# A change to a kernel

A Trainium2 kernel in raw Bass. Each change is traced through the code before it is run; then its result is given, and at the end why.

## The inputs

From the reference program:

~~~python
D_MODEL = 2048
BATCH = 1
SEQ = 256
DEPTH = 1
CHUNK = 64
D_MIX = D_MODEL
D_A = D_MIX // 2
D_B = D_MIX // 4
D_C = D_MIX - D_A - D_B
CONV_A = 3
GMLP_BLOCK = 128
HEADS_B = 4
HEAD_DIM_B = D_B // HEADS_B
CONV_C = 31
D_IN = 3 * D_A + 2 * D_B + 2 * D_C
N_EXPERTS = 32
N_GROUPS = 8
EXPERTS_PER_GROUP = N_EXPERTS // N_GROUPS
TOP_K = 2
D_EXPERT = D_MODEL // 4
MOE_BLOCK = 256
LN_EPS = 1e-5
DEEPNORM_ALPHA = (2 * DEPTH) ** 0.25
DEEPNORM_BETA = (8 * DEPTH) ** -0.25
kernel_name = "hybrid_conv_gmlp_conformer_grouped_moe_deepnorm"
_drawn_inputs = setup_inputs
def setup_inputs(seed: int = 0) -> dict:
    key = jax.random.key(seed)
    ks = jax.random.split(key, 24)
    L, D, E, F = DEPTH, D_MODEL, N_EXPERTS, D_EXPERT
    nrm = lambda k, shape, scale: jax.random.normal(k, shape, jnp.float32) * scale
    return {
        "x": nrm(ks[0], (BATCH, SEQ, D), 1.0),
        "ln_in_g": 1.0 + nrm(ks[1], (D,), 0.02),
        "ln_in_b": nrm(ks[2], (D,), 0.02),
        "w_in": nrm(ks[3], (L, D, D_IN), D ** -0.5),
        "conv_a": nrm(ks[4], (L, CONV_A, D_A), CONV_A ** -0.5),
        "gate_ws": nrm(ks[5], (L, HEADS_B, GMLP_BLOCK, GMLP_BLOCK), GMLP_BLOCK ** -0.5),
        "gate_bs": 1.0 + nrm(ks[6], (L, HEADS_B, GMLP_BLOCK), 0.1),
        "ln_v_g": 1.0 + nrm(ks[7], (L, D_B), 0.02),
        "ln_v_b": nrm(ks[8], (L, D_B), 0.02),
        "conv_c": nrm(ks[9], (L, CONV_C, D_C), CONV_C ** -0.5),
        "conv_c_b": nrm(ks[10], (L, D_C), 0.02),
        "ln_c_g": 1.0 + nrm(ks[11], (L, D_C), 0.02),
        "ln_c_b": nrm(ks[12], (L, D_C), 0.02),
        "w_out": nrm(ks[13], (L, D_MIX, D), DEEPNORM_BETA * D_MIX ** -0.5),
        "ln1_g": 1.0 + nrm(ks[14], (L, D), 0.02),
        "ln1_b": nrm(ks[15], (L, D), 0.02),
        "w_router": nrm(ks[16], (D, E), D ** -0.5),
        "b_router": nrm(ks[17], (E,), 0.01),
        "w1": nrm(ks[18], (L, E, D, F), D ** -0.5),
        "w3": nrm(ks[19], (L, E, D, F), D ** -0.5),
        "w2": nrm(ks[20], (L, E, F, D), DEEPNORM_BETA * F ** -0.5),
        "ln2_g": 1.0 + nrm(ks[21], (L, D), 0.02),
        "ln2_b": nrm(ks[22], (L, D), 0.02),
    }
def setup_inputs(seed=0):
    import zlib
    import numpy as np
    out = dict(_drawn_inputs(seed))
    spreads = {}
    factors = {'ln_v_g': 8.0,
     'ln_v_b': 14.447,
     'conv_c_b': 3.38,
     'ln_c_g': 13.762,
     'ln_c_b': 8.0,
     'ln2_g': 7.641,
     'ln2_b': 7.818}
    for name, (base, spread) in spreads.items():
        noise = np.random.default_rng([zlib.crc32(name.encode()), seed]).standard_normal(out[name].shape)
        drawn = base * np.exp(spread * noise) if base else spread * noise
        out[name] = __import__('jax').numpy.asarray(drawn.astype(out[name].dtype))
    for name, factor in factors.items():
        out[name] = (out[name] * factor).astype(out[name].dtype)
    return out
~~~

## The kernel

This version passes the check below. Parts that the changes do not touch are left out, as marked.

~~~python
from contextlib import ExitStack
import concourse.bass as bass
from concourse import mybir
P = 128
F32 = mybir.dt.float32
F32R = mybir.dt.float32r
I32 = mybir.dt.int32
ALU = mybir.AluOpType
ACT = mybir.ActivationFunctionType
AX_X = mybir.AxisListType.X
EPS = 1e-5
ALPHA = 2.0 ** 0.25
FAR = 1e30
def hybrid_layer(nc, x, ln_in_g, ln_in_b, w_in, conv_a, gate_ws, gate_bs, ln_v_g, ln_v_b,
                 conv_c, conv_c_b, ln_c_g, ln_c_b, w_out, ln1_g, ln1_b, w_router, b_router,
                 w1, w3, w2, ln2_g, ln2_b, out):
    _, SEQ, D = x.shape
    TT = SEQ // P
    KT = D // P
    TAPS_A, D_A = conv_a.shape[1:]
    TAPS_C, D_C = conv_c.shape[1:]
# ... lines 22 to 27 left out
    CW = 512
    CT = CW // P
    NG, GE = 8, 4
    CAP = 64
    BLOCKS = SEQ // CAP
# ... lines 33 to 40 left out
    HALF = KT // 2
    SPLIT_FILLS = 32
    COMBINED = (4, 2)
# ... lines 44 to 47 left out
    PAD_A, PAD_C = TAPS_A - 1, TAPS_C - 1
    assert TT == 2 and BLK == P and D_A == 2 * CW and D_B == D_C == CW and HEADS == CT
    assert TWO * STEP_UNITS % SLOTS == 0 and PAIRS % TWO == 0
    UNIT = 4
    UNITS = KT // UNIT
    U_LEN = UNIT * CW
    UNIT_FLOATS = 2 * U_LEN
    assert UNIT_FLOATS == HALF * CW == TT * D
    N_UNITS = N_MIX * UNITS
    SPLITS = 3
    PRODUCTS = ((0, 0), (0, 1), (1, 0))
    GROUPS = KT // 4
# ... lines 60 to 66 left out
    assert len(in_cols) == N_IN
    with ExitStack() as ctx:
        def sb(name, shape, dt=F32):
            return ctx.enter_context(nc.sbuf_tensor(name, shape, dt))
        def sem(name):
            return ctx.enter_context(nc.semaphore(name))
        def aligned():
            return (nc.sbuf_base + 31) // 32 * 32
        ring_at = aligned()
# ... lines 76 to 79 left out
        c_at = aligned()
        area_c = sb("area_c", [P, KT, SEQ])
        d_at = aligned()
        area_d = sb("area_d", [P, KT, SEQ])
        area_g = sb("area_g", [P, 2, D])
        psum = ctx.enter_context(nc.psum_tensor("psum", [P, 8, CW], F32))
        raw_bytes = 4 * 2 * UNIT_FLOATS
        w_high = [nc.alloc_sbuf_tensor_at(f"w_high{b}", [P, UNIT, CW], F32R, offset=ring_at + raw_bytes + 4 * U_LEN * b)
# ... lines 88 to 95 stand in the diff
            return ring[:, u // 2, (u % 2) * U_LEN:(u % 2 + 1) * U_LEN].rearrange("p (k c) -> p k c", k=UNIT)
        flat_a = area_a[:].rearrange("p t d -> p (t d)")
        flat_g = area_g[:].rearrange("p t d -> p (t d)")
        def quarter(flat, n):
            return flat[:, n * CT * SEQ:(n + 1) * CT * SEQ]
        plain = quarter(flat_a, 0).rearrange("p (c s) -> p c s", c=CT)
        sigm = quarter(flat_a, 1).rearrange("p (c s) -> p c s", c=CT)
        work = quarter(flat_a, 2).rearrange("p (c s) -> p c s", c=CT)
        v_rows = quarter(flat_a, 3).rearrange("p (k c) -> p k c", k=2)
        u_cm = quarter(flat_g, 0).rearrange("p (c s) -> p c s", c=CT)
        v_tm = quarter(flat_g, 1).rearrange("p (t c) -> p t c", t=TT)
        yc = quarter(flat_g, 2).rearrange("p (c s) -> p c s", c=CT)
# ... lines 108 to 110 left out
        for parts, width in ((CT, PAD_C + SEQ), (CT, PAD_A + SEQ), (1, CW), (CT, ROWS), (HEADS, BLK), (HEADS, BLK),
# ... lines 112 to 114 left out
        assert at <= UNIT_FLOATS
        glu, gated_x, rows_all, chan, ws_raw, ws_t, ln_all = smalls
        tile_sums = glu
        ln_rows = ln_all[0:2 * KT, 0, :]
        rows = rows_all[0:ROWS, 0, :]
        ln_chan = sb("ln_chan", [P, 4, KT])
        gain = sb("gain", [P, 2, KT])
# ... lines 122 to 124 left out
        before = sb("before", [P, P])
# ... lines 126 to 134 left out
        c_rstd = sb("c_rstd", [P, 2, SEQ])
# ... lines 136 to 141 left out
        flat_d = area_d[:].rearrange("p k s -> p (k s)")
        y_sb = flat_d[:, 0:NC * CW].rearrange("p (b d) -> p b d", b=NC)
        y_high, y_low = (nc.alloc_sbuf_tensor_at(f"y_{name}", [P, 2, CW], F32R, offset=d_at + 4 * 2 * CW * i)
                         for i, name in enumerate(("high", "low")))
# ... lines 146 to 149 left out
        router_w = sb("router_w", [P, 2 * KT * E])
        w_rt, w_scaled = (router_w[:, n * KT * E:(n + 1) * KT * E].rearrange("p (k e) -> p k e", k=KT)
# ... lines 152 to 158 left out
        gathered = area_c[:].rearrange("p k s -> p (k s)")[:, 0:KT * P].rearrange("p (k s) -> p k s", k=KT)
        hidden_t_2 = area_c[:].rearrange("p k s -> p (k s)")[:, KT * P:KT * P + CW].rearrange("p (f s) -> p f s", f=FT)
        one_hot_t_2 = nc.alloc_sbuf_tensor_at("one_hot_t_2", [P, TT, P], F32R, offset=c_at + 4 * (KT * P + CW))
# ... lines 162 to 177 left out
        in_high, in_low = sem("in_high_ready"), sem("in_low_ready")
        consts = sem("consts_ready")
        units_done = sem("units_done")
        experts_done = sem("expert_units_done")
        drained = [sem(f"psum_drained{i}") for i in range(3)]
        extra_ready, extra_drained = sem("extra_ready"), sem("extra_drained")
        dve_step = sem("dve_step")
        var_ready, root_ready = sem("var_ready"), sem("root_ready")
        scale_ready, normed, stats_done = sem("norm_scale_ready"), sem("normed"), sem("stats_done")
        h0_ready, vn_ready, conv_c_step = sem("h0_ready"), sem("vn_ready"), sem("conv_c_step")
        z_ready, z_used, y_b_done = sem("z_ready"), sem("z_used"), sem("y_b_done")
# ... lines 189 to 194 stand in the diff
        tile0_done, part_ready, part_kept = sem("first_tile_products_done"), sem("logit_part_ready"), sem("logit_part_kept")
        normed_late = sem("second_half_normed")
        w_sums_ready, rows_summed, rows_kept = sem("w_sums_ready"), sem("rows_summed"), sem("rows_kept")
        r_turned, r_kept, logits_fixed = sem("sums_turned"), sem("sums_kept"), sem("logits_fixed")
        logits_ready, probs_ready, picks_ready, ranks_ready = (
            sem(n) for n in ("logits_ready", "probs_ready", "picks_ready", "ranks_ready"))
        flag_ready = sem("flag_ready")
# ... lines 202 to 212 left out
        def slot_of(m):
            assert m not in HELD
# ... lines 215 to 218 left out
            return 16 * sum(2 if i < SPLIT_FILLS else 1
                            for i in range(m + 1) if i not in HELD and slot_of(i) == slot_of(m))
        SPREAD_BANK = 6
        def quarter_of(m, r):
            if m == HELD[1]:
                return flat_a[:, r * D:(r + 1) * D]
            if m == HELD[0]:
# ... lines 226 to 233 stand in the diff
            return row.partition_broadcast(P)
        def group_of(g, t):
            half, r = divmod(g, 2)
            rows_of = area_a[:, t, half * D // 2:(half + 1) * D // 2].rearrange("p (s k) -> p k s", s=P)
            return (area_b[:, t, g * CW:(g + 1) * CW].rearrange("p (k s) -> p k s", k=UNIT),
                    rows_of[:, r * UNIT:(r + 1) * UNIT])
        block = ctx.enter_context(nc.Block())
        @block.sync
        def _(sp):
            for t in range(TT):
                sp.dma_start(area_a[:, t, :], x[0, t * P:(t + 1) * P, :]).then_inc(s_x[t], 16)
                if t == 0:
                    for r, src in enumerate((ln_in_g, ln_in_b)):
                        sp.dma_start(ln_rows[r * KT:(r + 1) * KT, :],
# ... lines 248 to 269 left out
            def load_quarter(m, r):
                sp.dma_start(quarter_of(m, r), half_matrix(m % STEP_UNITS, m // STEP_UNITS)[:, r * D:(r + 1) * D]).then_inc(
                    held_loaded[HELD.index(m)] if m in HELD else loaded[slot_of(m)], 16)
            ahead = {UNITS * N_IN + 4 + i: at for i, at in enumerate(((2, 0), (2, 1), (7, 1), (0, 0), (0, 1), (1, 0), (1, 1)))}
            for u in range(N_UNITS):
# ... lines 275 to 279 left out
                if u >= UNITS:
                    sp.wait_ge(units_done, u - UNITS + 1)
                sp.dma_start(raw_unit(u), src.rearrange("(q k p) c -> q p k c", q=UNITS, p=P)[q]).then_inc(
                    raw_loaded[q], 16)
                if u == UNITS * (N_IN + 2) - 1:
                    load_norm_rows()
                    sp.wait_ge(y_b_done, 1)
                    sp.wait_ge(yc_done, CT)
                    sp.wait_ge(drained[0], 4)
                if u in ahead:
                    load_quarter(*ahead[u])
                if u == UNITS - 1:
# ... lines 292 to 295 left out
                    for r, src in enumerate((ln1_g[0], ln1_b[0])):
                        sp.dma_start(ln_rows[r * KT:(r + 1) * KT, :], src.rearrange("(k p) -> k p", p=P)).then_inc(s_ln, 16)
# ... lines 298 to 308 left out
            for freed, quarters in ((UNITS - 3, ((3, 0),)), (UNITS - 2, ((3, 1), (6, 0), (6, 1))),
                                    (UNITS - 1, ((4, 0), (5, 0))), (UNITS, ((4, 1), (5, 1), (7, 0), (HELD[0], 0), (HELD[0], 1)))):
                sp.wait_ge(units_done, N_UNITS - UNITS + freed)
# ... lines 312 to 379 left out
            for t in range(TT):
                for h in range(2):
                    sp.wait_ge(y_out, 2 * t + h + 1)
                    cols = slice(h * D // 2, (h + 1) * D // 2)
# ... lines 384 to 386 left out
        def _(pool):
# ... lines 388 to 399 left out
            nc.gpsimd.memset(gated_x[:, :, 0:PAD_A], 0.0).then_inc(consts, 1)
            pool.wait_ge(consts, 8)
            nc.gpsimd.memset(ws_t[P // 2:P, :, 0:BLK // 2], 0.0).then_inc(consts, 1)
            def input_low(k):
                pool.wait_ge(in_high, TT * k + 1)
                tiles = slice(4 * k, 4 * k + 4)
                nc.gpsimd.tensor_tensor(in_part[1][:, tiles, 0:P], area_d[:, tiles, 0:P],
                                        in_part[0][:, tiles, 0:P].bitcast(F32), ALU.subtract).then_inc(in_low_pool, 1)
# ... lines 408 to 411 left out
            nc.gpsimd.tensor_scalar(rows_1, rows_1, ALPHA, None, ALU.mult).then_inc(rows_scaled, 1)
        CONSTS = 9
        @block.tensor
        def _(pe):
            pe.wait_ge(consts, CONSTS)
            def turn_rows(ready, t):
                for g in range(KT // 4):
# ... lines 419 to 426 left out
            pe.transpose(psum[:, 7, 0:2 * KT], ln_rows, ident[0:2 * KT, 0:2 * KT]).then_inc(ln_turned, 1)
            def keep_clock(n, bank):
                for _ in range(n):
                    pe.matmul(psum[:, bank, 0:2 * TT * CAP], ones[:], slot_no[:].rearrange("p t s -> p (t s)"),
                              start=True, stop=True)
            keep_clock(5, 4)
            turn_rows(normed, 0)
            pe.wait_ge(ln_chan_ready, 1)
            turn_rows(normed, 1)
            pe.wait_ge(h_cm_ready[0], 1)
            keep_clock(4, 0)
            def unit(u):
# ... lines 439 to 448 stand in the diff
                    if n == 0:
                        pe.wait_ge(in_high, TT * (q + 1))
                        pe.wait_ge(in_low_pool, q + 1)
                        pe.wait_ge(in_low, q + 1)
                    for k in range(UNIT):
                        kk = UNIT * q + k
                        for c in range(CT):
                            for a, b in PRODUCTS:
                                mm = pe.matmul(o[:, c, :], w[a][:, k, c * P:(c + 1) * P], in_part[b][:, kk, :],
                                               start=kk == 0 and a + b == 0 and c % 2 == 0,
                                               stop=kk == KT - 1 and a == 1, skip_group_check=True)
                    mm.then_inc(units_done, 1)
                    if q in after:
                        after[q]()
            def tokens(n, after=()):
                after = dict(after)
                if n >= 3:
                    pe.wait_ge(drained[n % 3], n // 3)
                o = chunk_psum(n)
                for q in range(UNITS):
                    w = unit(UNITS * n + q)
                    if n == N_IN:
                        pe.wait_ge(in_high, TT * KT // 4 + (1 if q == 0 else UNITS))
                        pe.wait_ge(in_low, GROUPS + (1 if q == 0 else UNITS))
                    by_tile = n >= N_IN and q == UNITS - 1
                    order = [(k, t) for k in range(UNIT) for t in range(TT)]
                    if by_tile:
                        order.sort(key=lambda at: at[1])
                    for k, t in order:
                        kk = UNIT * q + k
                        for a, b in PRODUCTS:
                            mm = pe.matmul(o[:, t, :], in_part[a][:, kk, t * P:(t + 1) * P], w[b][:, k, :],
                                           start=kk == 0 and a + b == 0, stop=kk == KT - 1 and a == 1)
                        if by_tile and (k, t) == (UNIT - 1, 0):
                            mm.then_inc(tile0_done, 1)
                    mm.then_inc(units_done, 1)
                    for job, c in after.get(q, ()):
# ... lines 486 to 488 left out
            for c in range(CT):
# ... lines 490 to 492 left out
            pe.transpose(psum[:, 6, CT * ROWS:CT * ROWS + 2 * KT], ln_rows,
                         ident[0:2 * KT, 0:2 * KT]).then_inc(extra_ready, 1)
            pe.wait_ge(s_ws, 16)
            for h in range(HEADS):
                mm = pe.transpose(psum[:, 7, h * P:(h + 1) * P], ws_raw[:, h, :], ident[:])
            mm.then_inc(extra_ready, 1)
            channels(1)
            tokens(2)
# ... lines 501 to 507 stand in the diff
                                   start=True, stop=True)
            mm.then_inc(z_ready, 1)
            channels(5)
# ... lines 511 to 517 stand in the diff
                pe.wait_ge(c_sq, 1)
                pe.matmul(psum[:, 7, 0:SEQ], mean_w[:], tile_sums[:, 2, 0:SEQ], start=True, stop=True).then_inc(c_var, 1)
            channels(8, {0: mean_c, 2: variance_c})
            channels(9)
            pe.wait_ge(w_sums_ready, 1)
            pe.matmul(psum[:, 6, 0:2 * E], ones[:], w_sums.rearrange("p r e -> p (r e)"),
                      start=True, stop=True).then_inc(rows_summed, 1)
            def turn_sums(c):
# ... lines 526 to 531 left out
                for t in range(TT):
                    if t == 0:
                        pe.wait_ge(first_sums, c + 1)
                    else:
                        if c == NC - 1:
                            fold_part()
                        pe.wait_ge(drained[n % 3], n // 3 + 1)
                    for j in range(CT):
# ... lines 540 to 542 left out
            def logits_part(c):
                if c == 0:
                    pe.wait_ge(drained[2], 4)
                pe.wait_ge(r_kept, TT * (c + 1))
                for j in range(CT):
                    mm = pe.matmul(psum[j * E:(j + 1) * E, 4, 0:SEQ], w_scaled[:, CT * c + j, :],
                                   area_d[:, CT * c + j, :], start=c == 0, stop=c == NC - 2, skip_group_check=True)
                if c == NC - 2:
                    mm.then_inc(part_ready, 1)
            def fold_part():
                pe.wait_ge(part_kept, 1)
                for t in range(TT):
                    pe.matmul(psum[:, 5, t * E:(t + 1) * E], logit_part[:, t * P:(t + 1) * P], fold[:],
                              start=t == 0, stop=False, skip_group_check=True)
            def logits_rest():
                for t in range(TT):
                    pe.wait_ge(r_kept, TT * (NC - 1) + t + 1)
                    for k in range(KT - CT, KT):
                        mm = pe.matmul(psum[:, 5, t * E:(t + 1) * E], area_d[:, k, t * P:(t + 1) * P],
                                       w_scaled[:, k, :], start=False, stop=k == KT - 1, skip_group_check=True)
# ... lines 563 to 582 left out
            pe.matmul(psum[:, 1, 0:2 * E], before[:], picks, start=True, stop=False, skip_group_check=True)
            pe.matmul(psum[:, 1, 2 * E:3 * E], ones[:], picks[:, 0:E], start=False, stop=False, skip_group_check=True)
            pe.matmul(psum[:, 1, E:3 * E], ones[:], picks, start=False, stop=True,
                      skip_group_check=True).then_inc(ranks_ready, 1)
# ... lines 587 to 593 left out
            def arrived(m):
                pair = (m // 2 * 2, m // 2 * 2 + 1)
                if m % 2 == 0:
                    for n in pair:
                        if n in HELD:
                            pe.wait_ge(held_loaded[HELD.index(n)], 16 * 2)
                        else:
                            pe.wait_ge(loaded[slot_of(n)], arrivals(n))
                elif LATE <= m < LATE + 6:
# ... lines 603 to 611 left out
            def combine(it, c):
# ... lines 613 to 617 left out
                for t in range(TT):
                    bank = COMBINED[c % 2] + t
                    pe.matmul(psum[:, bank, :], one_hot_t[:, t, :], y_high[:, c % 2, :], start=True, stop=False)
                    mm = pe.matmul(psum[:, bank, :], one_hot_t[:, t, :], y_low[:, c % 2, :], start=False, stop=True)
                mm.then_inc(comb_ready, 1)
            def combine_apart(it, c):
# ... lines 624 to 628 left out
                for t in range(TT):
                    bank = 2 * (c % 2) + t
                    pe.matmul(psum[:, bank, :], one_hot_t_2[:, t, :], y_high[:, c % 2, :], start=True, stop=False)
                    mm = pe.matmul(psum[:, bank, :], one_hot_t_2[:, t, :], y_low[:, c % 2, :], start=False, stop=True)
# ... lines 633 to 640 left out
            def unit_products(it, s, halves_of, behind, first=False, row=None, units=range(2 * UNITS)):
                for j in units:
# ... lines 643 to 645 left out
                    for k in range(UNIT):
                        kk = UNIT * (j % UNITS) + k
                        for i in range(2):
                            mm = pe.matmul(psum[i * CAP:(i + 1) * CAP, j // UNITS, :],
                                           gathered[:, kk, i * CAP:(i + 1) * CAP], w[i][:, k, :],
# ... lines 651 to 791 left out
        def _(act):
# ... lines 793 to 795 left out
            def normalise_tile(t):
                act.wait_ge(scale_ready, t + 1)
                for h in range(2):
                    cols = slice(h * D // 2, (h + 1) * D // 2)
                    act.activation(area_b[:, t, cols], area_a[:, t, cols], ACT.Identity,
                                   scale=rstd[:, t, 2:3], bias=rstd[:, t, 3:4]).then_inc(normed, 1)
            def normalise_group(g):
                for t in range(TT):
                    dst, src = group_of(g, t)
                    act.activation(dst, src, ACT.Identity,
# ... lines 806 to 808 left out
            def high(u):
                act.wait_ge(raw_loaded[u % UNITS], 16 * (u // UNITS + 1))
                if u >= SPLITS:
                    act.wait_ge(units_done, u - SPLITS + 1)
                act.activation(w_high[u % SPLITS][:], raw_unit(u), ACT.Copy).then_inc(high_ready, 1)
            def input_plain(g):
                t, k = divmod(4 * g, KT)
                act.wait_ge(extra_ready, g + 1)
                for j in range(4):
                    ins = act.activation(area_d[:, k + j, t * P:(t + 1) * P], psum[:, g, j * P:(j + 1) * P],
# ... lines 819 to 821 left out
            def input_high(g):
                t, k = divmod(4 * g, KT)
                e, n = brought[g]
                act.wait_ge(h_cm_ready[e], n + 1)
                at = slice(k, k + 4), slice(t * P, (t + 1) * P)
                act.activation(in_part[0][:, at[0], at[1]], area_d[:, at[0], at[1]], ACT.Copy).then_inc(in_high, 1)
            root(1, slice(0, 1))
            normalise_tile(0)
            act.wait_ge(ln_turned, 1)
            act.activation(ln_chan[:, 0:2], psum[:, 7, 0:2 * KT].rearrange("p (r k) -> p r k", r=2),
                           ACT.Copy).then_inc(ln_chan_ready, 1)
            act.wait_ge(ln_chan_ready, 1)
            root(2, slice(1, 2))
            normalise_tile(1)
            input_high(0)
            high(0)
            input_high(4)
            for q in range(1, GROUPS):
# ... lines 840 to 842 left out
                if q < SPLITS:
                    high(q)
# ... lines 845 to 849 left out
            def keep_small():
                act.wait_ge(extra_ready, TT * KT // 4 + 1)
                act.activation(chan[:], psum[:, 6, 0:CT * ROWS].rearrange("p (c r) -> p c r", c=CT),
                               ACT.Copy).then_inc(extra_drained, 1)
                act.activation(ln_chan[:, 2:4], psum[:, 6, CT * ROWS:CT * ROWS + 2 * KT].rearrange(
                    "p (r k) -> p r k", r=2), ACT.Copy).then_inc(extra_drained, 1)
                act.wait_ge(extra_ready, TT * KT // 4 + 2)
                wsp = psum[:, 7, :].rearrange("p (h i) -> p h i", h=HEADS)
                act.activation(ws_t[0:P // 2], wsp[0:P // 2], ACT.Copy)
                act.activation(ws_t[P // 2:P, :, BLK // 2:], wsp[P // 2:P, :, BLK // 2:],
                               ACT.Copy).then_inc(extra_drained, 1)
            def after_chunk(n):
                act.wait_ge(units_done, UNITS * (n + 1))
                if n == 0:
# ... lines 864 to 876 stand in the diff
                for c in range(CT):
                    act.activation(area_d[:, 12 + c, :], yc[:, c, :], ACT.Silu,
                                   scale=chan[:, c, TAPS_C + 1:TAPS_C + 2],
                                   bias=chan[:, c, TAPS_C + 2:TAPS_C + 3]).then_inc(yc_done, 1)
            def output_high(q):
                act.wait_ge(units_done, UNITS * (N_IN - 1) + q + 1)
                if q == 0:
                    act.wait_ge(drained[0], 3)
                elif q == 1:
                    act.wait_ge(drained[0], 4)
                elif q == 2:
                    act.wait_ge(y_b_done, 1)
                else:
                    act.wait_ge(yc_done, CT)
                rows_q = slice(4 * q, 4 * q + 4)
                act.activation(in_part[0][:, rows_q, :], area_d[:, rows_q, :], ACT.Copy).then_inc(in_high, 1)
            def keep_sums(c):
                for t in range(TT):
                    act.wait_ge(r_turned, TT * c + t + 1)
                    act.activation(area_d[:, CT * c:CT * (c + 1), t * P:(t + 1) * P],
                                   psum[:, 6 + t, :].rearrange("p (j s) -> p j s", j=CT),
                                   ACT.Copy).then_inc(r_kept, 1)
            for u in range(1, N_UNITS):
                if u >= SPLITS:
                    high(u)
# ... lines 902 to 905 left out
                if u == 4 * UNITS:
                    root(3, slice(0, TT))
# ... lines 908 to 917 left out
                if u == UNITS * N_IN + 2:
                    act.wait_ge(rows_summed, 1)
                    act.activation(logit_rows, psum[:, 6, 0:2 * E].rearrange("p (r e) -> p r e", r=2),
                                   ACT.Copy).then_inc(rows_kept, 1)
# ... lines 922 to 930 left out
            act.activation(logit_part, psum[:, 4, 0:SEQ], ACT.Copy).then_inc(part_kept, 1)
            keep_sums(3)
            root(4, slice(0, TT))
# ... lines 934 to 946 left out
            def keep_y_high(it, c, close=False):
# ... lines 948 to 950 left out
                act.activation(y_high[:, c % 2, :], psum[:, 4 + c, :], ACT.Copy).then_inc(y_high_ready, 1)
            def keep_slot_gates(it):
                act.wait_ge(slot_gates_ready, it + 1)
                act.activation(slot_gate[0:CAP], psum[0:CAP, 3, 0:1], ACT.Copy)
                act.activation(slot_gate[CAP:P], psum[CAP:P, 3, 1:2], ACT.Copy).then_inc(slot_gates_kept, 1)
            def keep_turned(it, hidden_to, one_hot_to):
                act.wait_ge(ht_ready, it + 1)
                act.activation(hidden_to, psum[:, 0, :].rearrange("p (f s) -> p f s", f=FT),
                               ACT.Copy).then_inc(ht_drained, 1)
                act.wait_ge(gt_ready, it + 1)
                act.activation(one_hot_to[:], psum[:, 1, 0:TT * P].rearrange("p (t s) -> p t s", t=TT),
                               ACT.Copy).then_inc(gt_drained, 1)
# ... lines 963 to 976 left out
            def last_step():
# ... lines 978 to 984 left out
                for c in range(NC):
                    keep_y_high(it - 1, c)
                    if c == 1:
                        act.wait_ge(gt_ready, PAIRS)
                        act.activation(one_hot_t_2[:], halves(psum[:, 0, 0:TT * P]), ACT.Copy).then_inc(gt_drained, 1)
                act.wait_ge(half_turned, 1)
                act.activation(hidden_t_2[:, 0:FT // 2], halves(psum[:, 0, 0:FT // 2 * P]), ACT.Copy).then_inc(half_kept, 1)
                act.wait_ge(ht_ready, PAIRS)
                act.activation(hidden_t_2[:, FT // 2:FT], halves(psum[:, 1, 0:FT // 2 * P]),
                               ACT.Copy).then_inc(ht_drained, 1)
# ... lines 995 to 1012 left out
            root(5, slice(0, TT))
        @block.vector
        def _(dve):
            v = nc.vector
            steps = [0]
            def link(ins):
                steps[0] += 1
                ins.then_inc(dve_step, 1)
                dve.wait_ge(dve_step, steps[0])
            def variance(t):
                v.tensor_scalar(rstd[:, t, 0], mv[:, t, 1], EPS, None, ALU.add).then_inc(var_ready, 1)
# ... lines 1024 to 1026 left out
            def norm_scale(n, one):
                inverse_root(n, one)
                v.scalar_tensor_tensor(out=rstd[:, one, 3], in0=mv[:, one, 0], scalar=-1.0, in1=rstd[:, one, 2],
                                       op0=ALU.mult, op1=ALU.mult).then_inc(scale_ready, one.stop - one.start)
            def scale_shift(t, h):
                dve.wait_ge(s_g, 32)
                cols = slice(h * D // 2, (h + 1) * D // 2)
                dst = area_b[:, t, cols]
                dve.wait_ge(normed, 2 * t + h + 1)
                link(v.tensor_tensor(dst, dst, area_g[:, 0, cols], ALU.mult))
                v.tensor_tensor(dst, dst, area_g[:, 1, cols], ALU.add).then_inc(h0_ready, 1)
            for t in range(TT):
                dve.wait_ge(s_x[t], 16)
                for c in range(NC):
                    link(v.bn_stats(stats[:, t, c, :], area_a[:, t, c * CW:(c + 1) * CW]))
                    if t == 1 and c == 0:
                        norm_scale(1, slice(0, 1))
                link(v.bn_aggr(mv[:, t, :], stats[:, t]))
                variance(slice(t, t + 1))
            norm_scale(2, slice(1, 2))
            dve.wait_ge(ln_chan_ready, 1)
            def input_low(q):
                tiles = slice(4 * q, 4 * q + 4)
                dve.wait_ge(in_high, TT * (q + 1))
                v.tensor_tensor(in_part[1][:, tiles, P:SEQ], area_d[:, tiles, P:SEQ],
                                in_part[0][:, tiles, P:SEQ].bitcast(F32), ALU.subtract).then_inc(in_low, 1)
            def input_plain(g):
                t, k = divmod(4 * g, KT)
                dve.wait_ge(extra_ready, g + 1)
                for j in range(4):
                    ins = v.tensor_scalar(area_d[:, k + j, t * P:(t + 1) * P],
                                          psum[:, g, j * P:(j + 1) * P], ln_chan[:, 0, k + j:k + j + 1],
                                          ln_chan[:, 1, k + j:k + j + 1], ALU.mult, ALU.add)
                ins.then_inc(h_cm_ready[0], 1)
            def low(u):
                dve.wait_ge(high_ready, u + 1)
                v.tensor_tensor(w_low[u % UNITS][:], raw_unit(u), w_high[u % SPLITS][:].bitcast(F32),
# ... lines 1064 to 1066 left out
            low(0)
# ... lines 1068 to 1070 left out
            low(1)
            input_low(2)
            low(2)
            input_low(3)
            def glu_product():
                dve.wait_ge(drained[0], 1)
                dve.wait_ge(drained[1], 1)
                dve.wait_ge(consts, CONSTS)
                dve.wait_ge(extra_drained, 3)
                dve.wait_ge(h0_ready, 2 * TT)
                link(v.tensor_tensor(glu[:, :, PAD_C:], plain, sigm, ALU.mult))
            def conv_c_taps(first, end):
                for k in range(first, end):
                    for c in range(CT):
                        if k >= 1:
                            dve.wait_ge(conv_c_step, (k - 1) * CT + c + 1)
                        tap = chan[:, c, k:k + 1]
                        src = glu[:, c, k:k + SEQ]
                        if k == 0:
                            ins = v.tensor_scalar(yc[:, c, :], src, tap, chan[:, c, TAPS_C:TAPS_C + 1],
                                                  ALU.mult, ALU.add)
                        else:
                            ins = v.scalar_tensor_tensor(out=yc[:, c, :], in0=src, scalar=tap, in1=yc[:, c, :],
                                                         op0=ALU.mult, op1=ALU.add)
                        ins.then_inc(conv_c_step, 1)
            v_ps = chunk_psum(2)
            def v_statistics():
                dve.wait_ge(units_done, 3 * UNITS)
# ... lines 1099 to 1101 left out
                variance(slice(0, TT))
            def v_normalise():
                inverse_root(3, slice(0, TT))
                link(v.tensor_scalar(v_tm[:, 0, :], v_ps[:, 0, :], mv[:, 0, 0:1], rstd[:, 0, 2:3],
                                     ALU.subtract, ALU.mult))
                v.tensor_scalar(v_tm[:, 1, :], v_ps[:, 1, :], mv[:, 1, 0:1], rstd[:, 1, 2:3],
                                ALU.subtract, ALU.mult).then_inc(drained[2], 1)
                dve.wait_ge(drained[2], 1)
                dve.wait_ge(s_vrow, 16 * 3)
# ... lines 1111 to 1119 stand in the diff
                dve.wait_ge(drained[0], 2)
                v.tensor_tensor(area_d[:, 8:12, :], work, u_cm, ALU.mult).then_inc(y_b_done, 1)
            def add_tiles(src, first, summed):
                pair = tile_sums[:, first:first + 2, 0:SEQ]
                link(v.tensor_tensor(pair, src[:, 0:2, :], src[:, 2:4, :], ALU.add))
                v.tensor_tensor(pair[:, 0, :], pair[:, 0, :], pair[:, 1, :], ALU.add).then_inc(summed, 1)
            def sum_c():
                dve.wait_ge(conv_c_step, TAPS_C * CT)
                add_tiles(yc, 0, c_summed)
            def norm_c_difference():
                dve.wait_ge(c_mean, 1)
                mean = psum[:, 6:7, 0:SEQ].to_broadcast([P, CT, SEQ])
                link(v.tensor_tensor(yc, yc, mean, ALU.subtract))
                link(v.tensor_tensor(sigm, yc, yc, ALU.mult))
                add_tiles(sigm, 2, c_sq)
            def norm_c():
                dve.wait_ge(c_var, 1)
                v.tensor_scalar(c_rstd[:, 0, :], psum[:, 7, 0:SEQ], EPS, None, ALU.add).then_inc(c_varused, 1)
                dve.wait_ge(root_ready, 4)
                link(v.reciprocal(c_rstd[:, 0, :], c_rstd[:, 1, :]))
                v.tensor_tensor(yc, yc, c_rstd[:, 0:1, :].to_broadcast([P, CT, SEQ]), ALU.mult).then_inc(c_norm, 1)
            def router_weights():
                dve.wait_ge(s_rt, 16)
                dve.wait_ge(extra_drained, 2)
                for dst, r in ((w_scaled, 2), (w_rt, 3)):
                    by = ln_chan[:, r, :].unsqueeze(2).to_broadcast([P, KT, E])
                    link(v.tensor_tensor(dst, w_rt, by, ALU.mult))
                link(v.tensor_reduce(w_sums[:, 0, :], w_scaled.rearrange("p k e -> p e k"), AX_X, ALU.add))
                v.tensor_reduce(w_sums[:, 1, :], w_rt.rearrange("p k e -> p e k"), AX_X,
                                ALU.add).then_inc(w_sums_ready, 1)
            def gated_input(a):
# ... lines 1151 to 1157 stand in the diff
                first = CT * TAPS_A * a
                for k in range(begin, end):
                    for c in range(CT):
                        if k >= 1:
                            dve.wait_ge(conv_step, first + (k - 1) * CT + c + 1)
                        tap = chan[:, c, ROW_A + TAPS_A * a + k:ROW_A + TAPS_A * a + k + 1]
                        src = gated_x[:, c, k:k + SEQ]
                        if k == 0:
                            ins = v.tensor_scalar(work[:, c, :], src, tap, None, ALU.mult)
                        else:
                            ins = v.scalar_tensor_tensor(out=work[:, c, :], in0=src, scalar=tap, in1=work[:, c, :],
                                                         op0=ALU.mult, op1=ALU.add)
                        ins.then_inc(conv_step, 1)
            def gate_a(a):
# ... lines 1172 to 1179 stand in the diff
                v.tensor_tensor(in_part[1][:, tiles, :], area_d[:, tiles, :], in_part[0][:, tiles, :].bitcast(F32),
                                ALU.subtract).then_inc(in_low, 1)
            def residual(n):
                cols = slice((n - N_IN) * CW, (n - N_IN + 1) * CW)
                for t in range(TT):
                    if t == 0:
                        dve.wait_ge(tile0_done, n - N_IN + 1)
                    else:
                        dve.wait_ge(units_done, UNITS * (n + 1))
                    v.scalar_tensor_tensor(out=area_a[:, t, cols], in0=area_b[:, t, cols], scalar=ALPHA,
                                           in1=chunk_psum(n)[:, t, :], op0=ALU.mult, op1=ALU.add).then_inc(
                                               first_sums if t == 0 else drained[n % 3], 1)
                    if t == 0:
                        dve.wait_ge(first_sums, n - N_IN + 1)
                    else:
                        dve.wait_ge(drained[n % 3], n // 3 + 1)
# ... lines 1196 to 1198 left out
            link(v.tensor_reduce(fold[:], ident[:].rearrange("p (j e) -> p e j", e=E), AX_X, ALU.add))
            low(3)
            scale_shift(0, 0)
            low(4)
            scale_shift(0, 1)
            low(5)
            scale_shift(1, 0)
            low(6)
            scale_shift(1, 1)
            low(7)
            low(8)
            router_weights()
            low(9)
            low(10)
            glu_product()
            conv_c_taps(0, 1)
            low(11)
            conv_c_taps(1, 3)
            low(12)
            conv_c_taps(3, 5)
            low(13)
            conv_c_taps(5, 7)
            low(14)
            v_statistics()
            low(15)
            conv_c_taps(7, 8)
            low(16)
# ... lines 1226 to 1231 stand in the diff
            for i in range(3):
                low(23 + i)
                conv_c_taps(18 + 2 * i, 20 + 2 * i)
            low(26)
            gated_input(0)
            conv_a_taps(0, 0, 1)
            low(27)
            conv_a_taps(0, 1, 3)
            low(28)
            conv_c_taps(24, 26)
            low(29)
            conv_c_taps(26, 28)
            low(30)
            gate_a(0)
            conv_c_taps(28, 29)
            low(31)
            conv_c_taps(29, TAPS_C)
            low(32)
# ... lines 1250 to 1255 stand in the diff
            low(37)
            norm_c()
            low(38)
            gated_input(1)
            conv_a_taps(1, 0, 1)
            low(39)
            conv_a_taps(1, 1, 3)
            low(40)
            low_output(0, 0)
            low(41)
# ... lines 1266 to 1269 left out
            for n in range(N_IN, N_MIX):
                for u in range(UNITS * n + 2, min(UNITS * n + 6, N_UNITS)):
                    low(u)
                residual(n)
            variance(slice(0, TT))
            norm_scale(5, slice(0, TT))
# ... lines 1276 to 1282 left out
            for t in range(TT):
                link(v.scalar_tensor_tensor(out=logit_bias[:, t * E:(t + 1) * E], in0=logit_rows[:, 0, :],
                                            scalar=rstd[:, t, 3:4], in1=logit_rows[:, 1, :],
                                            op0=ALU.mult, op1=ALU.add))
            dve.wait_ge(logits_ready, 1)
            for t in range(TT):
                ins = v.scalar_tensor_tensor(out=small[:, t * E:(t + 1) * E], in0=psum[:, 5, t * E:(t + 1) * E],
                                             scalar=rstd[:, t, 2:3], in1=logit_bias[:, t * E:(t + 1) * E],
                                             op0=ALU.mult, op1=ALU.add)
# ... lines 1292 to 1296 left out
            link(v.tensor_tensor(t2(sel), t2(probs), b_rt[:].unsqueeze(1).to_broadcast([P, TT, E]), ALU.add))
# ... lines 1298 to 1308 left out
            link(v.tensor_reduce(g4(wins), beats, AX_X, ALU.add))
            link(v.scalar_tensor_tensor(out=small, in0=wins, scalar=GE - 2.5, in1=sel, op0=ALU.is_ge, op1=ALU.mult))
            scores, first, scratch = (rt_2[:, 2 * TT * E + n * NGT:2 * TT * E + (n + 1) * NGT] for n in range(3))
            link(v.tensor_reduce(scores, g4(small), AX_X, ALU.add))
# ... lines 1313 to 1317 left out
            link(v.tensor_tensor(c3, c3, group_key[:], ALU.mult))
            link(v.tensor_reduce(best, c3, AX_X, ALU.max))
            link(v.tensor_tensor(d3, c3, by_tile, ALU.is_equal))
            v.scalar_tensor_tensor(out=g4(picks), in0=g4(wins), scalar=GE - 2.5,
                                   in1=first.unsqueeze(2).to_broadcast([P, NGT, GE]),
                                   op0=ALU.is_ge, op1=ALU.mult).then_inc(picks_ready, 1)
# ... lines 1324 to 1330 left out
            link(v.scalar_tensor_tensor(out=rank[:, :, 0:E], in0=t2(psum[:, 1, 0:TT * E]), scalar=1.0, in1=t2(picks),
                                        op0=ALU.add, op1=ALU.mult))
            place(0, 0)
            for g in range(UNITS // 2, UNITS):
                for t in range(TT):
                    dst, src = group_of(g, t)
                    v.tensor_scalar(dst, src, rstd[:, t, 2:3], rstd[:, t, 3:4], ALU.mult, ALU.add).then_inc(
# ... lines 1338 to 1340 left out
            link(v.tensor_tensor(small, probs, picks, ALU.mult))
            v.tensor_scalar(overflow[:], best[:, 0:1], float(CAP), None, ALU.is_gt).then_inc(flag_ready, 1)
            dve.wait_ge(flag_ready, 1)
            link(v.tensor_reduce(best, t2(small), AX_X, ALU.add))
            link(v.reciprocal(best, best))
            for b in range(BLOCKS + 1):
                ins = v.tensor_tensor(gate[:, :, b * E:(b + 1) * E], t2(small),
                                      best.unsqueeze(2).to_broadcast([P, TT, E]), ALU.mult)
            ins.then_inc(gates_done, 1)
            for b in range(1, BLOCKS + 1):
                link(v.tensor_scalar(rank[:, :, b * E:(b + 1) * E], rank[:, :, 0:E], -1.0 * CAP * b, None, ALU.add))
# ... lines 1352 to 1355 left out
            def hide(it, last=False):
# ... lines 1357 to 1362 left out
                for h in range(2):
                    cols = slice(h * CW // 2, (h + 1) * CW // 2)
                    ins = v.scalar_tensor_tensor(out=hidden[:, cols].rearrange("p (r n) -> p n r", r=2),
# ... lines 1366 to 1368 left out
                                                 op0=ALU.mult, op1=ALU.mult)
# ... lines 1370 to 1376 left out
            def keep_combined(c, at):
                dve.wait_ge(comb_ready, c + 1)
                cols = slice(c * CW, (c + 1) * CW)
                v.tensor_scalar(area_a[:, 0, cols], psum[:, at, :], 1.0, None, ALU.mult)
                v.tensor_scalar(area_a[:, 1, cols], psum[:, at + 1, :], 1.0, None, ALU.mult).then_inc(comb_added, 1)
            def add_combined(it, c, at, done=False, fresh=False):
# ... lines 1383 to 1385 left out
                cols = slice(c * CW, (c + 1) * CW)
                v.tensor_tensor(area_a[:, 0, cols], area_a[:, 0, cols], psum[:, at, :], ALU.add)
                v.tensor_tensor(area_a[:, 1, cols], area_a[:, 1, cols], psum[:, at + 1, :],
                                ALU.add).then_inc(comb_added, 1)
# ... lines 1390 to 1393 left out
            def add_last(c):
                dve.wait_ge(comb_ready, NC * (PAIRS - 1) + c + 1)
                cols = slice(c * CW, (c + 1) * CW)
                for t in range(TT):
                    v.tensor_tensor(area_a[:, t, cols], area_a[:, t, cols], psum[:, 2 * (c % 2) + t, :],
                                    ALU.add).then_inc(comb_added if t == TT - 1 else first_added, 1)
# ... lines 1400 to 1482 left out
            for m in range(2 * TT):
# ... lines 1484 to 1490 left out
                v.scalar_tensor_tensor(out=area_b[:, t, cols], in0=area_b[:, t, cols], scalar=rstd[:, t, 2:3],
                                       in1=ln2_shift[:, cols], op0=ALU.mult, op1=ALU.add).then_inc(y_out, 1)
# ... lines 1493 to 1511 left out
~~~

## The check

Each version is built for the chip and then run in the instruction-level simulator with its race detector on. The run must end, and the outputs must be finite and agree with the reference within bounds. A version can fail by a data race, a semaphore race, a deadlock, NaN or inf, wrong values, a read of memory that it has not written, or a refusal by the build. The simulator fills memory that was never written with NaN and refuses most reads of bytes that still belong to an earlier tile.

## Change 1, to the kernel above

~~~diff
--- before.py
+++ after.py
@@ -88,8 +88,11 @@
                   for b in range(SPLITS)]
         w_low = [nc.alloc_sbuf_tensor_at(f"w_low{q}", [P, UNIT, CW], F32R, offset=ring_at + 4 * U_LEN * q)
                  for q in range(UNITS)]
-        in_part = [nc.alloc_sbuf_tensor_at("in_high", [P, KT, SEQ], F32R, offset=c_at),
-                   nc.alloc_sbuf_tensor_at("in_low", [P, KT, SEQ], F32R, offset=ring_at + raw_bytes + 4 * U_LEN * SPLITS)]
+        low_at = ring_at + raw_bytes + 4 * U_LEN * SPLITS
+        APART = (c_at - low_at) // (4 * SEQ)
+        assert APART * 4 * SEQ == c_at - low_at
+        in_both = nc.alloc_sbuf_tensor_at("in_both", [P, APART + KT, SEQ], F32R, offset=low_at)
+        in_part = [in_both[:, APART:APART + KT, :], in_both[:, 0:KT, :]]
         assert raw_bytes + 4 * (U_LEN * SPLITS + KT * SEQ) <= 4 * 5 * UNIT_FLOATS
         def raw_unit(u):
             u = u % UNITS
@@ -189,6 +192,7 @@
         c_summed = sem("c_tiles_summed")
         c_mean, c_sq, c_var, c_varused, c_norm, yc_done = (
             sem(n) for n in ("c_mean_ready", "c_squares_ready", "c_var_ready", "c_var_used", "c_normed", "y_c_done"))
+        wide_kept = sem("wide_high_part_kept")
         conv_step = sem("conv_a_step")
         x1_ready, rows_scaled = sem("scaled_x1_ready"), sem("ln1_rows_scaled")
         rows_spread, first_sums, s_rows = sem("ln1_rows_spread"), sem("first_tile_sums"), sem("ln1_rows_loaded")
@@ -226,8 +230,13 @@
                 return (flat_d[:, 0:D], area_c[:].rearrange("p k s -> p (k s)")[:, KT * P:KT * P + D])[r]
             return slots[slot_of(m)][:, r * D:(r + 1) * D]
         def chunk_psum(n):
-            b = 2 * (n % 3)
+            assert n not in WIDE
+            b = 6 if n == 4 else 2 * (n % 3)
             return psum[:, b:b + 2, :]
+        WIDE = {3: 0, 5: 0, 6: 4, 7: 0}
+        def wide_psum(n):
+            banks = psum[:, WIDE[n]:WIDE[n] + CT, :]
+            return banks[:, :, 0:SEQ], banks[:, :, SEQ:2 * SEQ]
         def channel_psum(n):
             return chunk_psum(n).rearrange("p b (c s) -> p (b c) s", s=SEQ)
         def spread(row):
@@ -439,10 +448,36 @@
                 pe.wait_ge(high_ready, u + 1)
                 pe.wait_ge(low_ready, u + 1)
                 return w_high[u % SPLITS], w_low[u % UNITS]
+            def wide_channels(n, after):
+                for q in range(UNITS):
+                    high, low = unit(UNITS * n + q)
+                    for k in range(UNIT):
+                        kk = UNIT * q + k
+                        for c in range(CT):
+                            chan_cols = slice(c * P, (c + 1) * P)
+                            bank = psum[:, WIDE[n] + c, :]
+                            pe.matmul(bank.rearrange("p (r s) -> p r s", r=2), high[:, k, chan_cols],
+                                      in_both[:, kk:kk + APART + 1:APART, :], start=kk == 0, stop=False,
+                                      skip_group_check=True)
+                            mm = pe.matmul(bank[:, 0:SEQ], low[:, k, chan_cols], in_part[0][:, kk, :], start=False,
+                                           stop=kk == KT - 1, skip_group_check=True)
+                    mm.then_inc(units_done, 1)
+                    if q in after:
+                        after[q]()
             def channels(n, after=()):
                 after = dict(after)
-                if n >= 3:
-                    pe.wait_ge(drained[n % 3], n // 3)
+                if n == 3:
+                    pe.wait_ge(drained[0], 1)
+                    pe.wait_ge(drained[1], 1)
+                elif n == 4:
+                    pe.wait_ge(extra_drained, 3)
+                elif n == 6:
+                    pe.wait_ge(z_used, 1)
+                    pe.wait_ge(drained[1], 2)
+                elif n > 4:
+                    pe.wait_ge(drained[(n - 2) % 3], (n - 2) // 3 + 1)
+                if n in WIDE:
+                    return wide_channels(n, after)
                 o = channel_psum(n)
                 for q in range(UNITS):
                     w = unit(UNITS * n + q)
@@ -501,7 +536,7 @@
             channels(3)
             channels(4)
             pe.wait_ge(vn_ready, 1)
-            z = psum[:, 6:8, :].rearrange("p b (h s) -> p (b h) s", s=SEQ)
+            z = psum[:, 4:6, :].rearrange("p b (h s) -> p (b h) s", s=SEQ)
             for h in range(HEADS):
                 for t in range(TT):
                     mm = pe.matmul(z[:, h, t * P:(t + 1) * P], v_tm[:, t, h * P:(h + 1) * P], ws_t[:, h, :],
@@ -511,7 +546,7 @@
             channels(6)
             channels(7)
             def mean_c():
-                pe.wait_ge(z_used, 1)
+                pe.wait_ge(drained[0], 3)
                 pe.wait_ge(c_summed, 1)
                 pe.matmul(psum[:, 6, 0:SEQ], mean_w[:], tile_sums[:, 0, 0:SEQ], start=True, stop=True).then_inc(c_mean, 1)
             def variance_c():
@@ -864,13 +899,13 @@
                     act.activation(plain, channel_psum(n), ACT.Copy).then_inc(drained[0], 1)
                 elif n == 1:
                     act.activation(sigm, channel_psum(n), ACT.Sigmoid).then_inc(drained[1], 1)
-                elif n == 3:
-                    act.activation(u_cm, channel_psum(n), ACT.Copy).then_inc(drained[0], 1)
-                elif n == 4 or n == 7:
-                    if n == 4:
-                        act.wait_ge(conv_c_step, CT)
-                    else:
+                elif n in WIDE:
+                    if n == 7:
                         act.wait_ge(drained[2], 2)
+                    dst = {3: u_cm, 5: gated_x[:, :, PAD_A:], 6: area_d[:, 0:CT, :], 7: plain}[n]
+                    act.activation(dst, wide_psum(n)[0], ACT.Copy).then_inc(wide_kept, 1)
+                elif n == 4:
+                    act.wait_ge(conv_c_step, CT)
                     act.activation(plain, channel_psum(n), ACT.Copy).then_inc(drained[1], 1)
             def silu_c():
                 act.wait_ge(c_norm, 1)
@@ -1111,9 +1146,12 @@
                 link(v.tensor_tensor(v_tm, v_tm, v_rows[:, 0:1, :].to_broadcast([P, TT, CW]), ALU.mult))
                 v.tensor_tensor(v_tm, v_tm, v_rows[:, 1:2, :].to_broadcast([P, TT, CW]),
                                 ALU.add).then_inc(vn_ready, 1)
+            def add_parts(n, dst):
+                dve.wait_ge(wide_kept, list(WIDE).index(n) + 1)
+                return v.tensor_tensor(dst, dst, wide_psum(n)[1], ALU.add)
             def gate_b():
                 dve.wait_ge(z_ready, 1)
-                z = psum[:, 6:8, :].rearrange("p b (h s) -> p (b h) s", s=SEQ)
+                z = psum[:, 4:6, :].rearrange("p b (h s) -> p (b h) s", s=SEQ)
                 link(v.tensor_tensor(work[:, :, 0:P], z[:, :, 0:P], gate_shift, ALU.add))
                 v.tensor_tensor(work[:, :, P:SEQ], z[:, :, P:SEQ], gate_shift, ALU.add).then_inc(z_used, 1)
                 dve.wait_ge(z_used, 1)
@@ -1151,7 +1189,10 @@
                 n = N_FIRST + 3 * a
                 dve.wait_ge(units_done, UNITS * (n + 2))
                 dve.wait_ge(drained[1], 2 + a)
-                v.tensor_tensor(gated_x[:, :, PAD_A:], plain, channel_psum(n + 1), ALU.mult).then_inc(drained[2], 1)
+                if a == 0:
+                    link(add_parts(n + 1, gated_x[:, :, PAD_A:]))
+                v.tensor_tensor(gated_x[:, :, PAD_A:], plain, gated_x[:, :, PAD_A:] if a == 0 else channel_psum(n + 1),
+                                ALU.mult).then_inc(drained[2], 1)
                 dve.wait_ge(drained[2], 2 + a)
                 dve.wait_ge(y_b_done, 1)
             def conv_a_taps(a, begin, end):
@@ -1172,8 +1213,10 @@
                 n = N_FIRST + 3 * a + 2
                 dve.wait_ge(conv_step, CT * TAPS_A * (a + 1))
                 dve.wait_ge(units_done, UNITS * (n + 1))
-                v.tensor_tensor(area_d[:, CT * a:CT * (a + 1), :], work, channel_psum(n),
-                                ALU.mult).then_inc(drained[0], 1)
+                dst = area_d[:, CT * a:CT * (a + 1), :]
+                if a == 0:
+                    link(add_parts(n, dst))
+                v.tensor_tensor(dst, work, dst if a == 0 else channel_psum(n), ALU.mult).then_inc(drained[0], 1)
             def low_output(q, turn):
                 dve.wait_ge(in_high, TT * KT // 4 + turn + 1)
                 tiles = slice(4 * q, 4 * q + 4)
@@ -1226,6 +1269,8 @@
             v_normalise()
             for i in range(5):
                 low(17 + i)
+                if i == 1:
+                    add_parts(3, u_cm).then_inc(drained[0], 1)
                 conv_c_taps(8 + 2 * i, 10 + 2 * i)
             low(22)
             gate_b()
@@ -1250,6 +1295,7 @@
             sum_c()
             low(33)
             low(34)
+            add_parts(7, plain).then_inc(drained[1], 1)
             low(35)
             norm_c_difference()
             low(36)
~~~

### Trace

1. Hunks in order.
- `in_both` is one F32R tensor from `low_at`, and `in_part` becomes two slices of it.
- New semaphore `wide_kept`.
- `WIDE = {3: 0, 5: 0, 6: 4, 7: 0}`, `wide_psum`, and chunk 4 moved to banks 6-7.
- PE: `wide_channels` and new entry waits in `channels`.
- z moves from banks 6-7 to 4-5; `mean_c` waits on `drained[0]` at 3.
- ACT: chunks 3, 5, 6, 7 copy half of each bank to `u_cm`, `gated_x`, `area_d[:, 0:CT]`, `plain`, with `wide_kept`.
- DVE: `add_parts`; z view; `gated_input`, `gate_a`; calls `add_parts(3, u_cm)` and `add_parts(7, plain)`.

2. Are the bytes of `in_part` unchanged? `low_at` equals the old in_low offset. APART rows of 1024 bytes reach exactly `c_at`, and the assert demands it. raw_bytes = 32768 and 4*U_LEN*SPLITS = 24576, both multiples of 1024, and `area_a` and `area_b` are 16384 bytes each. The ring allocation lines are left out; with slots of 16384 bytes the difference is a multiple of 1024. If only five slots lay in front of `area_a`, APART would be 56, with six 72.

3. Is the moving operand legal? `in_both[:, kk:kk+APART+1:APART, :]` names rows kk and kk+APART. At kk=0, APART=72: rows 0 and 72; at kk=15: 15 and 87, the last of 88 rows. At APART=72 the step is 72*256 = 18432 elements (14336 at 56). The Trainium skill's SBUF page says a step of 32768 overflows the 16-bit field; both fit. Partitions come from dim 0. The count is 512 elements per partition, matching one bank's 512 output columns, which `tokens` already streams.

4. What lands where? Row kk is the low input part and goes to columns 0:256; row kk+APART is the high part and goes to 256:512. So the first half collects high·low and, from the second matmul, low·high; the second half collects high·high. Those are exactly the three PRODUCTS, each once.

5. Do the flags work? Each c has its own bank. At kk=0 the first matmul has start=True over the whole bank, so it clears and overwrites all 512 columns. The low·high matmul then has start=False and adds on set bits. No later start occurs in that bank within the chunk. The upper half never has stop=True, but the PSUM page says last_mm has no observable effect, and `skip_group_check=True` stands on both.

6. PSUM occupancy by chunk, with N_IN=10 and N_FIRST=4 inferred from 5120/512 and from the order of use.
- Chunk 3, banks 0-3: waits `drained[0]`≥1 and `drained[1]`≥1, the ACT reads of chunks 0 and 1.
- Chunk 4, banks 6-7: waits `extra_drained`≥3, after the last small copy in `keep_small`.
- z, banks 4-5: `vn_ready` follows DVE's `drained[2]` increment, the last read of chunk 2.
- Chunk 5, banks 0-3: (5-2)%3=0, value 2, given by `add_parts(3, u_cm)`.
- Chunk 6, banks 4-7: `z_used` for 4-5 and `drained[1]`≥2 for chunk 4.
- Chunk 7, banks 0-3: `drained[2]`≥2, from `gated_input(0)` after its add.
- Chunk 8, banks 4-5: `drained[0]`≥3, from `gate_a(0)`.
- Chunk 9, banks 0-1: `drained[1]`≥3, from `add_parts(7, plain)`.
- Chunk 10, banks 2-3: the same value 3 in `tokens`. Chunk 11, banks 4-5: `drained[2]`≥3, chunk 8. Chunk 12, banks 0-1: `drained[0]`≥4, chunk 9.
Every reuse has its reader behind it.

7. `mean_c` writes bank 6 during chunk 8, where chunk 6 last lived. `drained[0]`≥3 covers DVE's add, which itself followed ACT's copy through `wide_kept`≥3. Bank 7 in `variance_c` comes later on PE and is covered too.

8. Could ACT and DVE meet in one bank? ACT reads columns 0:256 and DVE reads 256:512 of the same banks, which would collide if concurrent. `dve.wait_ge(wide_kept, list(WIDE).index(n) + 1)` gives 1, 2, 3, 4 for 3, 5, 6, 7, and ACT increments once per copy in that order. They are serial, and ACT's `units_done` wait puts both behind PE.

9. Destinations before and after.
- `u_cm`: ACT writes at the same point as before; `gate_b` waits `drained[0]`≥2, now the add.
- `gated_x[:, :, PAD_A:]`: the pool memset touches only 0:PAD_A, and DVE first reads it in the add after `wide_kept`≥2. The add is linked, then the product runs in place over the same elements.
- `area_d[:, 0:CT]`: ACT writes after units_done 28. Its readers for the input split finished before PE passed `in_low` and `in_low_pool`. `output_high(0)` waits `drained[0]`≥3, after the product.
- `plain` for chunk 7: ACT waits `drained[2]`≥2, the end of `gated_input(0)`'s read; `gated_input(1)` waits `drained[1]`≥3.

10. Semaphore origins: `drained[0]` is ACT 1, DVE 2, 3, 4, and DVE waited for 1 in `glu_product`. `drained[1]` is ACT 1, 2, then DVE 3, and DVE waited for 2 in `gated_input(0)`. No increment can overtake another.

11. Deadlock? ACT's `high(u)` waits units_done u-2.
- `add_parts(3)` stands after low(18). It needs ACT's after_chunk(3), which needs 16 units; chunk 4 does not wait for it. Even if that call stood after high(21), 19 units need only low(18).
- `gated_input(0)` after low(26) needs 24 units; chunk 5 waits on the add at low(18).
- Chunk 6 needs `gate_b`, after low(22).
- `gate_a(0)` after low(30) needs 28 units, and chunk 7 is released after low(26).
- `add_parts(7)` after low(34) needs 32 units; chunk 9 starts at unit 36. No cycle.
The calls to `after_chunk` are in left-out lines. If they skipped 5 and 6, `wide_kept` would stall; the printed body begins with a general wait and then selects by n, and nothing printed shows a skip.

12. Operand legality: each DVE add has one PSUM input and SBUF output, all F32. ACT reads PSUM and writes SBUF. Slices of `in_part` accept the same indexing and `.bitcast`. `chunk_psum`'s assert bars 3, 5, 6, 7: `gated_input` and `gate_a` evaluate `channel_psum` only for a=1, giving 8 and 9; the conditional expression skips it at a=0. ACT calls it for 0, 1, 4.

13. Weighing: no printed fault was met. The riskiest new access is ACT's and DVE's split reading of banks 0-3 while PE wants them back, closed by `wide_kept` and `drained[(n - 2) % 3]`. The remaining doubt is the unseen `after_chunk` calls and the wide-spanning `in_both` pattern. The forecast is a pass.

Verdict before the run: it passes the check (chance of passing: 79 in 100).

### Result

The version passed the check. It also gave the right result on a Trainium2 chip.

## Why change 1 passed

A near version read memory that it had not written, or went out of bounds:

~~~text
RuntimeError: Attempt to read data for sbuf tensor in_both_58 (id: 22) accessed memory that's potentially conflicting with
  - in_high_56 (line 91, 
~~~

From that version to this one:

~~~diff
--- before.py
+++ after.py
@@ -89,11 +89,10 @@
         w_low = [nc.alloc_sbuf_tensor_at(f"w_low{q}", [P, UNIT, CW], F32R, offset=ring_at + 4 * U_LEN * q)
                  for q in range(UNITS)]
-        in_part = [nc.alloc_sbuf_tensor_at("in_high", [P, KT, SEQ], F32R, offset=c_at),
-                   nc.alloc_sbuf_tensor_at("in_low", [P, KT, SEQ], F32R, offset=ring_at + raw_bytes + 4 * U_LEN * SPLITS)]
-        assert raw_bytes + 4 * (U_LEN * SPLITS + KT * SEQ) <= 4 * 5 * UNIT_FLOATS
         low_at = ring_at + raw_bytes + 4 * U_LEN * SPLITS
         APART = (c_at - low_at) // (4 * SEQ)
         assert APART * 4 * SEQ == c_at - low_at
         in_both = nc.alloc_sbuf_tensor_at("in_both", [P, APART + KT, SEQ], F32R, offset=low_at)
+        in_part = [in_both[:, APART:APART + KT, :], in_both[:, 0:KT, :]]
+        assert raw_bytes + 4 * (U_LEN * SPLITS + KT * SEQ) <= 4 * 5 * UNIT_FLOATS
         def raw_unit(u):
             u = u % UNITS
~~~

The most fragile access is the moving operand `in_both[:, kk:kk+APART+1:APART, :]`, which fetches the low row kk and the high row kk+APART in one matmul. It depends on two things.

The first is geometry: `assert APART * 4 * SEQ == c_at - low_at` puts row APART exactly on the old in_high bytes.

The second is the name. `in_part = [in_both[:, APART:APART + KT, :], in_both[:, 0:KT, :]]` makes ACT, DVE and Pool write the split parts through the very tensor that PE reads.

The near version kept separate `in_high` and `in_low` allocations and laid `in_both` over them. Its run stopped with a read of `in_both_58` that is "potentially conflicting with" `in_high_56`. The deciding rule comes from that message: the simulator refuses most reads of bytes last written through another overlapping tensor. The refused read is likely the wide matmul's, since the message does not name the instruction.

The arithmetic also holds. In each bank columns 0:256 collect high·low and low·high, columns 256:512 collect high·high, and only the kk=0 matmul over the full bank has `start`. The ACT copy and the DVE add on the same banks are serialised by `wait_ge(wide_kept, list(WIDE).index(n) + 1)`. That the operand and layout also work on the chip is shown by the separate chip result.

The trace in hindsight. Steps 3 to 5 (operand, halves, flags) and 6 to 8 (bank reuse, ACT against DVE) carried the forecast, and these counts recompute: the `drained` values 2, 3 and 4, `wide_kept` 1 to 4. The trace missed the ownership risk: step 2 checked only byte positions and step 12 only indexing, and neither asked whether the parts are written under the name that PE reads. The APART values 56 and 72 in step 2 are guesses over left-out allocations, and step 11 rested on unseen `after_chunk` calls. The result settles both doubts of step 13: those calls reach chunks 5 and 6, and the wide `in_both` pattern is accepted.

To carry over. When a new tensor is laid over existing SBUF allocations so that one operand can span both, check that every writer of the bytes read goes through that same tensor, as well as that the offsets match.
